# A change to a kernel

A Trainium2 kernel in Tile. Each change is traced through the code before it is run; then its result is given, and at the end why.

## The inputs

From the reference program:

~~~python
D_MODEL = 1024
BATCH = 1
SEQ = 512
DEPTH = 2
CHUNK = 64
N_MIXERS = 2
N_LAYERS_A = (DEPTH + 1) // 2
N_LAYERS_B = DEPTH // 2
A_HEADS = 8
A_HEAD_DIM = 64
A_V_DIM = 2 * A_HEAD_DIM
Q_BLOCK = 128
T5_BUCKETS = 32
T5_MAX_DIST = 1024
B_HEADS = 16
B_HEAD_DIM = D_MODEL // B_HEADS
LEFT_CHUNKS = 8
BAND = (LEFT_CHUNKS + 1) * CHUNK
MAX_REL = 256
N_EXPERTS = 16
N_GROUPS = 4
E_PER_GROUP = N_EXPERTS // N_GROUPS
TOPK_GROUPS = 1
TOP_K = 2
D_FF_EXPERT = 512
NORM_EPS = 1e-6
NEG_INF = -1e30
kernel_name = "hybrid_diffattn_chunkattn_grouped_moe"
_drawn_inputs = setup_inputs
def setup_inputs(seed: int = 0) -> dict:
    key = jax.random.key(seed)
    ks = jax.random.split(key, 24)
    D, F, E = D_MODEL, D_FF_EXPERT, N_EXPERTS
    nrm = lambda k, shape, s: jax.random.normal(k, shape, jnp.float32) * s
    gain = lambda k, shape: 1.0 + 0.02 * jax.random.normal(k, shape, jnp.float32)
    return {
        "x": nrm(ks[0], (BATCH, SEQ, D), 1.0),
        "c": nrm(ks[1], (BATCH, D), 1.0),
        "ada_w": nrm(ks[2], (DEPTH, D, 6 * D), 0.5 * D ** -0.5),
        "ada_b": nrm(ks[3], (DEPTH, 6 * D), 0.01),
        "norm_mix_g": gain(ks[4], (DEPTH, D)),
        "norm_ffn_g": gain(ks[5], (DEPTH, D)),
        "t5_bias": nrm(ks[6], (T5_BUCKETS, A_HEADS), 0.2),
        "a_w_qkv": nrm(ks[7], (N_LAYERS_A, D, 3 * D), D ** -0.5),
        "a_q_gain": gain(ks[8], (N_LAYERS_A, A_HEAD_DIM)),
        "a_k_gain": gain(ks[9], (N_LAYERS_A, A_HEAD_DIM)),
        "a_lambda": nrm(ks[10], (N_LAYERS_A, 4, A_HEAD_DIM), 0.1),
        "a_subln_g": gain(ks[11], (N_LAYERS_A, A_V_DIM)),
        "a_w_o": nrm(ks[12], (N_LAYERS_A, D, D), D ** -0.5),
        "b_w_qkv": nrm(ks[13], (N_LAYERS_B, D, 3 * D), D ** -0.5),
        "b_q_gain": gain(ks[14], (N_LAYERS_B, B_HEAD_DIM)),
        "b_k_gain": gain(ks[15], (N_LAYERS_B, B_HEAD_DIM)),
        "b_rel_bias": nrm(ks[16], (N_LAYERS_B, B_HEADS, 2 * MAX_REL + 1), 0.2),
        "b_w_o": nrm(ks[17], (N_LAYERS_B, D, D), D ** -0.5),
        "router_w": nrm(ks[18], (D, E), D ** -0.5),
        "router_bias": nrm(ks[19], (E,), 0.01),
        "moe_w_gate": nrm(ks[20], (DEPTH, E, D, F), D ** -0.5),
        "moe_w_up": nrm(ks[21], (DEPTH, E, D, F), D ** -0.5),
        "moe_w_down": nrm(ks[22], (DEPTH, E, F, D), F ** -0.5),
    }
def setup_inputs(seed=0):
    import zlib
    import numpy as np
    out = dict(_drawn_inputs(seed))
    spreads = {}
    factors = {'norm_mix_g': 4.612,
     'a_q_gain': 7.605,
     'a_k_gain': 5.93,
     'a_subln_g': 3.519,
     'b_q_gain': 8.0,
     'b_k_gain': 8.0,
     'b_rel_bias': 4.97}
    for name, (base, spread) in spreads.items():
        noise = np.random.default_rng([zlib.crc32(name.encode()), seed]).standard_normal(out[name].shape)
        drawn = base * np.exp(spread * noise) if base else spread * noise
        out[name] = __import__('jax').numpy.asarray(drawn.astype(out[name].dtype))
    for name, factor in factors.items():
        out[name] = (out[name] * factor).astype(out[name].dtype)
    return out
~~~

## The kernel

This version passes the check below. Parts that the changes do not touch are left out, as marked.

~~~python
import math
from contextlib import ExitStack
import numpy as np
import concourse.bass as bass
import concourse.tile as tile
from concourse import mybir
from concourse._compat import with_exitstack
F32 = mybir.dt.float32
F32R = mybir.dt.float32r
BF = mybir.dt.bfloat16
F16 = mybir.dt.float16
I32 = mybir.dt.int32
AF = mybir.ActivationFunctionType
OP = mybir.AluOpType
AX = mybir.AxisListType
PSUM = bass.MemoryType.PSUM
DRAM = bass.MemoryType.DRAM
D = 1024
S = 512
NT = S // 128
NE = 16
FF = 512
EPS = 1e-6
NEG = -1e30
RELW = 640
OOB = 1024.0
class Ring:
    def __init__(self, nc, pool, tag, bufs):
        self.nc, self.pool, self.tag, self.bufs = nc, pool, tag, bufs
        self.todo, self.ready, self.live = [], [], []
    def add(self, items):
        self.todo.extend(items)
        self.pump()
    def pump(self):
        while len(self.live) < self.bufs and self.todo:
            ap = self.todo.pop(0)
            t = self.pool.tile([128, 2048], F32, tag=self.tag, name=self.tag, bufs=self.bufs)
            self.nc.sync.dma_start(t.rearrange("p (a b) -> p a b", b=ap.shape[-1]), ap)
            self.ready.append(t)
            self.live.append([t, False])
    def take(self):
        return self.ready.pop(0)
    def done(self, t):
        for v in self.live:
            if v[0] is t:
                v[1] = True
        while self.live and self.live[0][1]:
            self.live.pop(0)
        self.pump()
def run_streams(streams):
    live = [[g, float(tot), 0.0] for g, tot in streams]
    while live:
        s = min(live, key=lambda v: v[2] / v[1])
        try:
            s[2] += next(s[0])
        except StopIteration:
            live.remove(s)
# ... lines 58 to 66 left out
):
    nc = tc.nc
    V, A, P, G = nc.vector, nc.scalar, nc.tensor, nc.gpsimd
    ctx.enter_context(tc.manual_schedule())
    const = ctx.enter_context(tc.tile_pool(name="const", bufs=1))
    small = ctx.enter_context(tc.tile_pool(name="small", bufs=3))
    dram = ctx.enter_context(tc.tile_pool(name="dram", bufs=1, space=DRAM))
    ringp = ctx.enter_context(tc.tile_pool(name="ring", bufs=1))
    psum = ctx.enter_context(tc.tile_pool(name="psum", bufs=1, space=PSUM))
    def bank(tag, bufs):
        return psum.tile([128, 512], F32, tag=tag, name=tag, bufs=bufs)
    def bc_row(ap, off, n):
        return bass.AP(tensor=ap.tensor, offset=ap.offset + off, ap=[[0, 128], [1, n]])
    def col(ap, off, p, n=1):
        return bass.AP(tensor=ap.tensor, offset=ap.offset + off, ap=[[n, p], [1, n]])
    def flip(b):
        v = b.rearrange("p (t i) -> p t i", i=128)
        return bass.AP(tensor=v.tensor, offset=v.offset + 127, ap=[list(v.ap[0]), list(v.ap[1]), [-1, 128]])
    bg = []
    def bg_step(n=1):
        for _ in range(n):
            if bg:
                bg.pop(0)()
    def rsqrt(n, src, scale, eps, later=False, out=None):
        m = small.tile([128, n], F32, tag="rq_m", name="rq_m")
        i = small.tile([128, n], I32, tag="rq_i", name="rq_i")
        y = small.tile([128, n], F32, tag="rq_y", name="rq_y") if out is None else out
        t = small.tile([128, n], F32, tag="rq_t", name="rq_t")
        ops = [
            lambda: V.tensor_scalar(m, src, scale, eps, op0=OP.mult, op1=OP.add),
            lambda: V.tensor_scalar(i, m.bitcast(I32), 1, None, op0=OP.logical_shift_right),
            lambda: V.tensor_scalar(y.bitcast(I32), i, -1, 0x5F3759DF, op0=OP.mult, op1=OP.add)]
        ops += 3 * [
            lambda: V.tensor_mul(t, y, m),
            lambda: V.scalar_tensor_tensor(t, t, -0.5, y, op0=OP.mult, op1=OP.mult),
            lambda: V.scalar_tensor_tensor(y, t, 1.5, y, op0=OP.add, op1=OP.mult)]
        if later:
            bg.extend(ops)
# ... lines 105 to 108 left out
    xs = const.tile([128, NT, D], F32)
    x_rows = x.rearrange("b (t p) d -> p (b t) d", p=128)
    for t in range(NT):
        nc.sync.dma_start(xs[:, t, :], x_rows[:, t, :])
    ccol = const.tile([128, 8], F32)
    G.dma_start(ccol, col(c, 0, 128, 8))
    R_A = 3
    ring = Ring(nc, ringp, "ring", R_A)
    def ada_item(l, g, j):
        return bass.AP(tensor=ada_w.tensor, offset=ada_w.offset + (l * D + j) * 6 * D + g * 2048,
                       ap=[[8 * 6 * D, 128], [2048, 1], [1, 2048]])
    def qkv_item(w, blk, q):
        return bass.AP(tensor=w.tensor, offset=w.offset + blk * D + q * 256,
                       ap=[[8 * 3 * D, 128], [3 * D, 8], [1, 256]])
    def wo_item(w, q):
        return bass.AP(tensor=w.tensor, offset=w.offset + q * 256 * D,
                       ap=[[D, 128], [128 * D, 2], [1, D]])
    BLOCKS = []
    for q in range(4):
        BLOCKS += [("qkv", 0, q), ("qkv", 1, q), ("qkv", 2, q)]
        if q == 2:
            BLOCKS.append(("wo", 0, 0))
    BLOCKS += [("wo", 0, 1), ("wo", 0, 2), ("wo", 0, 3)]
    ADA_SEQ = [(0, 1), (0, 2), (1, 0), (1, 1), (1, 2)]
    ada_list = [(l, g, j) for l, g in ADA_SEQ for j in range(8)]
    ada_after = [0, 4, 4] + [3] * 10 + [2, 0, 0]
    def w_item(l, b):
        kind, i, q = b
        if kind == "qkv":
            return qkv_item(a_w_qkv if l == 0 else b_w_qkv, i, q)
        return wo_item(a_w_o if l == 0 else b_w_o, q)
# ... lines 140 to 147 left out
    jp = const.tile([128, 128], I32)
    G.iota(jp, pattern=[[1, 128]], base=0, channel_multiplier=-1)
    ident = const.tile([128, 128], F32)
    V.tensor_scalar(ident, jp, 0.0, None, op0=OP.is_equal)
    before = const.tile([128, 128], F16)
    V.tensor_scalar(before, jp, 0.0, None, op0=OP.is_gt)
    ones_b = const.tile([128, 128], F16)
    V.memset(ones_b, 1.0)
    ones_f = const.tile([128, 1], F32)
    V.memset(ones_f, 1.0)
    slot1 = const.tile([128, 128], F16)
    G.iota(slot1, pattern=[[1, 128]], base=1, channel_multiplier=0,
           allow_small_or_imprecise_dtypes=True)
    lower = const.tile([128, 4, 4], F32)
    V.memset(lower, 0.0)
    for e in range(1, 4):
        V.memset(lower[:, e, 0:e], 1.0)
    tokid = const.tile([128, NT, NE], F32)
    G.iota(tokid, pattern=[[128, NT], [0, NE]], base=-int(OOB), channel_multiplier=1,
           allow_small_or_imprecise_dtypes=True)
    aux = const.tile([128, NT, NE, 2], F16)
    V.tensor_copy(aux[:, :, :, 0], tokid)
    rw = const.tile([128, 8, 32], F32)
    V.memset(rw, 0.0)
    rws = const.tile([128, 8, NE], F32)
    G.dma_start(rws, bass.AP(tensor=router_w.tensor, offset=router_w.offset,
                             ap=[[8 * NE, 128], [NE, 8], [1, NE]]))
    V.tensor_copy(rw[:, :, :NE], rws)
    rb = const.tile([128, NE], F32)
    G.dma_start(rb, bc_row(router_bias, 0, NE))
    gmix = const.tile([128, 2, 8], F32)
    gffn = const.tile([128, 2, 8], F32)
    for l in range(2):
        G.dma_start(gmix[:, l, :], col(norm_mix_g, l * D, 128, 8))
        G.dma_start(gffn[:, l, :], col(norm_ffn_g, l * D, 128, 8))
    qg = const.tile([128, 2, 2], F32)
    for l, (a, b) in enumerate(((a_q_gain, a_k_gain), (b_q_gain, b_k_gain))):
        for h in range(2):
            G.dma_start(qg[64 * h:64 * h + 64, l, 0:1], col(a, 0, 64))
            G.dma_start(qg[64 * h:64 * h + 64, l, 1:2], col(b, 0, 64))
    gain = const.tile([128, 2, 1], F32)
    V.scalar_tensor_tensor(gain, qg[:, :, 0:1], 0.125, qg[:, :, 1:2], op0=OP.mult, op1=OP.mult)
    lambda_init = 0.8 - 0.6 * math.exp(0.0)
    subg = const.tile([128, 128], F32)
    G.dma_start(subg, bc_row(a_subln_g, 0, 128))
    V.tensor_scalar(subg, subg, 1.0 - lambda_init, None, op0=OP.mult)
    lamb = const.tile([128, 4, 64], F32)
    G.dma_start(lamb, bc_row(a_lambda, 0, 256))
    lpr = const.tile([128, 2, 64], F32)
    lam2 = const.tile([128, 4], F32)
    V.tensor_mul(lpr[:, 0, :], lamb[:, 0, :], lamb[:, 1, :])
    V.tensor_mul(lpr[:, 1, :], lamb[:, 2, :], lamb[:, 3, :])
    V.tensor_reduce(lam2[:, 0:2], lpr, axis=AX.X, op=OP.add)
    A.activation(lam2[:, 2:4], lam2[:, 0:2], AF.Exp)
    nlam = const.tile([128, 1], F32)
    V.tensor_sub(nlam, lam2[:, 3:4], lam2[:, 2:3])
    V.tensor_scalar(nlam, nlam, -lambda_init, None, op0=OP.add)
    csil = const.tile([128, 8], F32)
    cth = const.tile([128, 8], F32)
    A.activation(cth, ccol, AF.Exp, scale=-1.0)
    V.tensor_scalar(cth, cth, 1.0, None, op0=OP.add)
    V.reciprocal(cth, cth)
    V.tensor_mul(csil, ccol, cth)
    modd = dram.tile([2, 6 * D], F32, name="modd")
    rowsA = dram.tile([8, RELW], F32, name="rowsA")
    rowsB = dram.tile([16, RELW], F32, name="rowsB")
    rset = tc.tile_pool(name="rset", bufs=1)
    with rset as rp:
        t5s = rp.tile([32, 8], F32)
        G.dma_start(t5s, t5_bias)
        oh = rp.tile([32, RELW], F32)
        G.dma_start(oh, t5_onehot)
        ra = rp.tile([8, RELW], F32)
        for o, n in ((0, 512), (512, 128)):
            b = bank("o", 1)
            P.matmul(b[0:8, :n], t5s, oh[:, o:o + n], start=True, stop=True)
            V.tensor_copy(ra[:, o:o + n], b[0:8, :n])
        G.dma_start(rowsA, ra)
        rbt = rp.tile([16, RELW], F32)
        G.dma_start(rbt[:, 256:RELW], bass.AP(tensor=b_rel_bias.tensor, offset=b_rel_bias.offset,
                                              ap=[[513, 16], [1, RELW - 256]]))
        V.tensor_copy(rbt[:, 0:256], rbt[:, 256:257].to_broadcast([16, 256]))
        G.dma_start(rowsB, rbt)
    wsp = ctx.enter_context(tc.tile_pool(name="wsp", bufs=4))
    def split_half(raw, k, scale=None, eng=V):
        s = slice(1024 * k, 1024 * k + 1024)
        hi = wsp.tile([128, 1024], F32R, tag="whi", name="whi")
        lo = wsp.tile([128, 1024], F32R, tag="wlo", name="wlo")
        if scale is not None:
            V.tensor_mul(raw[:, s], raw[:, s], scale)
        A.activation(hi, raw[:, s], AF.Copy)
        eng.tensor_sub(lo, raw[:, s], hi.bitcast(F32))
        return hi, lo
    mod_ps, adap = {}, []
    mcol = const.tile([128, 2, 4, 8], F32)
    pe_bg = []
    def cols(mr, outs):
        for k in range(2):
            cb = bank("tr", 2)
            for j in range(4):
                P.transpose(cb[0:64, 128 * j:128 * j + 128], mr[:, 4 * k + j:512:8], ident)
            for n, o, g in outs:
                for hf in range(2):
                    V.tensor_copy(o[64 * hf:64 * hf + 64, 4 * k:4 * k + 4], cb[0:64, 32 * (n + hf):512:128])
        for n, o, g in outs:
            if g is not None:
                V.scalar_tensor_tensor(o, o, 1.0, g, op0=OP.add, op1=OP.mult)
    def ada_chunk(l, g, j):
        t = ring.take()
        if j == 0:
            mod_ps[0] = bank("ada", 1)
            ab = adap[0].tile([128, 512], F32, tag="adab", name="adab", bufs=1)
            for n in range(4):
                G.dma_start(ab[32 * n:32 * n + 32, :],
                            bass.AP(tensor=ada_b.tensor,
                                    offset=ada_b.offset + l * 6 * D + g * 2048 + n * 512,
                                    ap=[[0, 32], [1, 512]]))
            mod_ps[1] = ab
        for n in range(4):
            P.matmul(mod_ps[0][32 * n:32 * n + 32, :], csil[:, j:j + 1].to_broadcast([128, 32]),
                     t[:, n * 512:n * 512 + 512], start=(j == 0), stop=(j == 7))
        ring.done(t)
        if j < 7:
            return
        mr = adap[0].tile([128, 512], F32, tag="modrow", name="modrow", bufs=1)
        V.tensor_add(mr, mod_ps[0], mod_ps[1])
        for n in ((), (0, 1), (2, 3))[g]:
            o = g * 2048 + n * 512
            G.dma_start(modd[l:l + 1, o:o + 512], mr[32 * n:32 * n + 1, :])
        outs = ([(0, mcol[:, l, 0, :], None), (2, mcol[:, l, 1, :], gmix[:, l, :])],
                [(2, mcol[:, l, 2, :], None)], [(0, mcol[:, l, 3, :], gffn[:, l, :])])[g]
        pe_bg.append(lambda: cols(mr, outs))
    ssq = const.tile([128, NT, 2], F32)
    def square(t, nb, sq):
        A.activation(sq, xs[:, t, 512 * nb:512 * nb + 512], AF.Square, accum_out=ssq[:, t, nb:nb + 1])
    def first_parts():
        raw = ring.take()
        parts = [split_half(raw, k, eng=G) for k in range(2)]
        ring.done(raw)
        return parts
    def mixer(l, on_x, before_tail, tail_side, first):
        st = ExitStack()
        att = st.enter_context(tc.tile_pool(name="att", bufs=1))
        adap.append(att)
        hst = ExitStack()
        htp = hst.enter_context(tc.tile_pool(name="htp", bufs=1, side="right"))
        hT_hi = htp.tile([128, 8, S], F32R, name="hT_hi")
        hT_lo = htp.tile([128, 8, S], F32R, name="hT_lo")
        xn = [htp.tile([128, D], F32, tag="big", name="big", bufs=4) for _ in range(NT)]
# ... lines 297 to 300 left out
        ss = small.tile([128, NT], F32, tag="ssq", name="ss")
        V.tensor_add(ss, ssq[:, :, 0], ssq[:, :, 1])
        rs = rsqrt(NT, ss, 1.0 / D, EPS)
        for t, b in enumerate(xn):
            if t % 2:
                A.activation(b, xs[:, t, :], AF.Copy, scale=rs[:, t:t + 1])
            else:
                V.tensor_scalar(b, xs[:, t, :], rs[:, t:t + 1], None, op0=OP.mult)
        if l == 0:
            for j in range(8):
                ada_chunk(0, 0, j)
            while pe_bg:
                pe_bg.pop(0)()
        state = {}
        def load_split(i):
            raw = ring.take()
            parts = []
            def piece(k):
                parts.append(split_half(raw, k, state["g1"] if BLOCKS[i][0] == "wo" else None))
                if k == 1:
                    ring.done(raw)
            return parts, piece
        cur = first or first_parts()
        state["cur"] = load_split(1)
        acc = [bank("mm", 2), bank("mm", 2), bank("s", 2), bank("s", 2)]
        raw0 = att.tile([128, NT, 256], F32, tag="g1", name="raw0", bufs=1)
        def acc_j(j):
            wh, wl = cur[j // 4]
            w = slice(256 * (j % 4), 256 * (j % 4) + 256)
            for t in range(NT):
                for i, (a, b) in enumerate(((hT_hi, wh), (hT_lo, wh), (hT_hi, wl))):
                    P.matmul(acc[t][:, :256], a[:, j, 128 * t:128 * t + 128], b[:, w],
                             start=(j == 0 and i == 0), stop=(j == 7 and i == 2))
        for j in range(8):
# ... lines 335 to 338 left out
            f = att.tile([128, 512], F32, tag="hf", name="hf", bufs=2)
            A.activation(hT_hi[:, j, :], b, AF.Identity, scale=sj, bias=bj)
            if j % 2:
                A.activation(f, b, AF.Identity, scale=sj, bias=bj)
            else:
                V.tensor_scalar(f, b, sj, bj, op0=OP.mult, op1=OP.add)
            V.tensor_sub(hT_lo[:, j, :], f, hT_hi[:, j, :].bitcast(F32))
            if j:
# ... lines 347 to 350 left out
        for t in range(NT):
            A.activation(raw0[:, t, :], acc[t][:, :256], AF.Copy)
        qkvT = {}
        Tt = {}
        oT = {}
        def load_T(p):
            if p > 7:
                return
            n = 1 if l == 0 else 2
            rows = rowsA if l == 0 else rowsB
            for i in range(n):
                t = att.tile([128, 512], F32, tag="T", name="T", bufs=4)
                G.dma_start(t, bass.AP(tensor=rows.tensor, offset=rows.offset + (n * p + i) * RELW + 1,
                                       ap=[[1, 128], [1, 512]]))
                G.memset(t[64:128, 448:512], NEG)
                Tt[p, i] = t
        def post_qk(i, q, raw):
            sq = htp.tile([128, NT, 256], F32, tag="big", name="big", bufs=4)
            A.activation(sq, raw, AF.Square)
            ss = small.tile([128, 16], F32, tag="ss", name="ss")
            bg.extend([lambda: None] * 4)
            bg.append(lambda: V.tensor_reduce(ss, sq.rearrange("p t (h d) -> p (t h) d", d=64),
                                              axis=AX.X, op=OP.add))
            r = rsqrt(16, ss, 1.0 / 64, EPS, later=True)
            v3 = raw.rearrange("p t (h d) -> p (t h) d", d=64)
            bg.append(lambda: V.tensor_mul(v3, v3, r[:, :, None].to_broadcast([128, 16, 64])))
            state["post"] = (i, q, raw)
        def main_block(n):
            kind, i, q = BLOCKS[n]
            parts, _ = state["cur"]
            nxt = load_split(n + 1) if n + 1 < len(BLOCKS) else None
            adas = []
            if l == 0:
                adas = [ada_list.pop(0) for _ in range(ada_after[n])]
# ... lines 385 to 390 left out
            def tick():
                nonlocal n_y
                n_y += 1
                bg_step(2)
                if pe_bg and n_y in (3, 5):
                    pe_bg.pop(0)()
                if side and n_y >= slots_[-len(side)] and n_y in slots_:
                    side.pop(0)()
            if kind == "qkv":
                raw = (att if i == 2 else htp).tile([128, NT, 256], F32, tag="v" if i == 2 else "big", name="raw",
# ... lines 401 to 447 left out
        def flush_post():
# ... lines 449 to 452 left out
            t_ = att.tile([128, 2, S], F32, tag="qT" if i == 0 else "kT", name="qkT", bufs=2)
# ... lines 454 to 463 left out
        def main_stream(ns):
            for n in ns:
                for k, cst in enumerate(main_block(n)):
                    yield cst
                    if k == (9 if BLOCKS[n][0] == "qkv" else 5):
                        flush_post()
        def att_stream(q):
            qT, kT, v = qkvT[q, 0], qkvT[q, 1], qkvT[q, 2]
            ohi = att.tile([128, 2, S], F32R, tag="ohi", name="ohi", bufs=2)
            olo = att.tile([128, 2, S], F32R, tag="olo", name="olo", bufs=2)
            oT[q] = (ohi, olo)
            ob = {}
            def scores(pr, qt):
                nk = 128 * (qt + 1)
                st_ = small.tile([128, 6], F32, tag="st", name="st")
# ... lines 479 to 485 left out
                for m in range(2):
                    T = Tt[2 * q + pr, 0 if l == 0 else m]
                    p = att.tile([128, 512], F32, tag="p", name="p", bufs=4)
# ... lines 489 to 496 left out
            def weigh(pr, qt, pl, st_):
# ... lines 498 to 501 left out
                if l == 0:
                    V.tensor_mul(st_[:, 5:6], st_[:, 5:6], nlam)
                    bg_step(1)
                    V.tensor_scalar(p1[:, :nk], p1[:, :nk], st_[:, 5:6], None, op0=OP.mult)
                    bg_step(1)
                    V.scalar_tensor_tensor(p0[:, :nk], p0[:, :nk], st_[:, 4:5], p1[:, :nk],
                                           op0=OP.mult, op1=OP.add)
                    return [p0]
                V.tensor_scalar(p0[:, :nk], p0[:, :nk], st_[:, 4:5], None, op0=OP.mult)
                V.tensor_scalar(p1[:, :nk], p1[:, :nk], st_[:, 5:6], None, op0=OP.mult)
                return pl
            def turn(pr, qt, pl):
                nk = 128 * (qt + 1)
                r = []
                for m, p in enumerate(pl):
                    b = bank("tr", 2)
                    for kt in range(qt + 1):
                        s = slice(128 * kt, 128 * kt + 128)
                        P.transpose(b[:, s], p[:, s], ident)
                    pT = att.tile([128, 512], F32, tag="pT", name="pT", bufs=3)
                    if m == 0:
                        A.activation(pT[:, :nk], b[:, :nk], AF.Copy)
                    else:
                        V.tensor_copy(pT[:, :nk], b[:, :nk])
                    r.append(pT)
                return r
            def values(pr, qt, pT):
                w = 128 // len(pT)
                if qt == 0:
                    ob[pr] = bank("o", 1)
                for m, p in enumerate(pT):
                    o = ob[pr][:, 128 * qt + w * m:128 * qt + w * m + w]
                    for kt in range(qt + 1):
                        P.matmul(o, p[:, 128 * kt:128 * kt + 128],
                                 v[:, kt, 128 * pr + w * m:128 * pr + w * m + w],
                                 start=(kt == 0), stop=(kt == qt))
            def finish_a(pr):
                on = att.tile([128, 4, 128], F32, tag="on", name="on", bufs=2)
                A.activation(on, ob[pr], AF.Copy)
                if l == 0:
                    s4 = small.tile([128, 4], F32, tag="s4", name="s4")
                    osq = att.tile([128, 4, 128], F32, tag="hf", name="hf", bufs=2)
# ... lines 544 to 551 left out
            def finish_b(ohi, olo, pr, on):
                bg_step(len(bg))
                b = bank("tr", 2)
                for t in range(NT):
                    P.transpose(b[:, 128 * t:128 * t + 128], on[:, t, :], ident)
                oh_ = ohi[:, pr, :].rearrange("p (t i) -> p t i", i=128)
                A.activation(oh_, flip(b), AF.Copy)
                V.tensor_sub(olo[:, pr, :].rearrange("p (t i) -> p t i", i=128), flip(b), oh_.bitcast(F32))
# ... lines 560 to 583 left out
        def att_cost():
            return 25.5
        idx = {b: n for n, b in enumerate(BLOCKS)}
        groups = []
        for q in range(4):
            groups.append([idx["qkv", i, q] for i in range(3)] + ([idx["wo", 0, 0]] if q == 2 else []))
        groups.append([idx["wo", 0, 1], idx["wo", 0, 2]])
        load_T(0)
        groups[0] = groups[0][1:]
        post_qk(0, 0, raw0)
        for n, ns in enumerate(groups):
            streams = [(main_stream(ns), 4 * 2600.0 * len(ns) * (1.25 if n == 4 else 1.0))]
            if 1 <= n <= 4:
                streams.append((att_stream(n - 1), att_cost()))
            if n == 1:
                state["g1"] = att.tile([128, D], F32, tag="g1", name="g1", bufs=1)
# ... lines 600 to 602 left out
            if n == 4:
                state["finish_b"](*state.pop("fin"))
            if n == 3:
                hst.close()
                before_tail()
        return st, main_stream([idx["wo", 0, 3]])
    def weights_items(l):
        def gu(w, e, h):
            return bass.AP(tensor=w.tensor, offset=w.offset + (l * NE + e) * D * FF + h * 4 * FF,
                           ap=[[8 * FF, 128], [FF, 4], [1, FF]])
        def dn(e, h):
            return bass.AP(tensor=moe_w_down.tensor,
                           offset=moe_w_down.offset + (l * NE + e) * D * FF + h * 2 * D,
                           ap=[[4 * D, 128], [D, 2], [1, D]])
        it = []
        for e in range(NE + 1):
# ... lines 619 to 622 left out
        slot = []
# ... lines 624 to 627 left out
    R_M, R_N = 4, 5
    first = None
    for l in range(2):
        tp, mst = ExitStack(), ExitStack()
        hs = dram.tile([S, D], F32, name=f"hs{l}")
        yb = dram.tile([2 * S, D], F32, name=f"yb{l}")
        lgps = {}
        srw = small.tile([128, NE], F32, tag="srw", name="srw", bufs=2)
        rstd = small.tile([128, NT], F32, tag="rstd", name="rstd", bufs=2)
        T = {}
        def before_tail():
            T["ring"] = Ring(nc, mst.enter_context(tc.tile_pool(name="mring", bufs=1, side="right")), "mring", R_M)
            T["p"] = tp.enter_context(tc.tile_pool(name="trans", bufs=1, side="right"))
            T["ss"] = small.tile([128, NT], F32, tag="ssx", name="ssx")
            ring.add([a for _, a, w in items if w == 0])
            T["ring"].add([a for _, a, w in items if w == 1])
            if l == 0:
                ring.add([w_item(1, b) for b in BLOCKS])
# ... lines 646 to 648 left out
        def ring_of(w):
            return (ring, T["ring"], T.get("ring2"))[w]
# ... lines 651 to 664 left out
        def on_x(t):
            p = T["p"]
            bg_step(len(bg))
            if t == 0:
                T["rwa"] = p.tile([128, 8, 32], F32, name="rwa")
# ... lines 670 to 676 left out
            hT = p.tile([128, 8, 128], F32, tag="hTr", name="hTr", bufs=1)
            h = p.tile([128, D], F32, tag="h", name="h", bufs=2)
# ... lines 679 to 688 left out
            def rows():
                A.activation(h, xs[:, t, :], AF.Copy, scale=rstd[:, t:t + 1])
                nc.sync.dma_start(hs[128 * t:128 * t + 128, :], h)
# ... lines 692 to 695 left out
            T["lsb"] = p.tile([128, 128], F32, name="lsb")
# ... lines 697 to 705 left out
        mp = mst.enter_context(tc.tile_pool(name="moe", bufs=1))
# ... lines 707 to 709 left out
        sc = rt.tile(E4, F32, name="sc")
# ... lines 711 to 713 left out
        A.activation(sc, sc, AF.Exp, scale=-1.0)
        V.tensor_scalar(sc, sc, 1.0, None, op0=OP.add)
        V.reciprocal(sc, sc)
        sel = rt.tile(E4, F32, name="sel")
        V.tensor_tensor(sel, sc, rb[:, None, :].to_broadcast(E4), op=OP.add)
        s4 = sel.rearrange("p t (g e) -> p (t g) e", e=4)
        def beats(src, n):
            sh = [128, n, 4, 4]
            gt = rt.tile(sh, F16, name=f"gt{n}")
            eq = rt.tile(sh, F16, name=f"eq{n}")
            i0, i1 = src[:, :, None, :].to_broadcast(sh), src[:, :, :, None].to_broadcast(sh)
            rk = rt.tile([128, n, 4], F32, name=f"rk{n}")
            return rk, [
                lambda: V.tensor_tensor(gt, i0, i1, op=OP.is_gt),
                lambda: V.tensor_tensor(eq, i0, i1, op=OP.is_equal),
                lambda: V.tensor_tensor(eq, eq, lower[:, None, :, :].to_broadcast(sh), op=OP.mult),
                lambda: V.tensor_add(gt, gt, eq),
                lambda: V.tensor_reduce(rk, gt, axis=AX.X, op=OP.add)]
        pr6 = rt.tile([128, 16, 6], F32, name="pr6")
        gs = rt.tile([128, NT, 4], F32, name="gs")
# ... lines 734 to 749 left out
        top = rt.tile([128, 16, 4], F32, name="top")
        V.tensor_scalar(top, rk, 2.0, None, op0=OP.is_lt)
        rg_b = rkg.rearrange("p t g -> p (t g)")[:, :, None].to_broadcast([128, 16, 4])
        Mb = rt.tile(E4, F16, name="Mb")
# ... lines 754 to 760 left out
        posm = rt.tile(E4, F32, name="posm")
        ohk = {}
        def choice(k):
            r01 = rt.tile([128, 16, 4], F32, name=f"r{k}")
            ohk[k] = rt.tile(E4, F32, name=f"oh{k}")
            V.tensor_scalar(r01, rk, float(k), None, op0=OP.is_equal)
            V.scalar_tensor_tensor(ohk[k].rearrange("p t (g e) -> p (t g) e", e=4), rg_b, 0.0, r01,
                                   op0=OP.is_equal, op1=OP.mult)
# ... lines 769 to 772 left out
        idx = rt.tile([128, NE, 2], I32, name="idx")
        oneh = {}
        def slot_rows(e):
            o = oneh[e] = mp.tile([128, NT, 128], F16, tag="oneh", name="oneh", bufs=2)
            for t in range(NT):
                V.tensor_scalar(o[:, t, :], slot1, posm[:, t, e:e + 1], None, op0=OP.is_equal)
        def slot_index(e):
            b = bank("tr", 2)
            o = oneh.pop(e)
            for t in range(NT):
                P.matmul(b[:, 0:2], o[:, t, :], aux[:, t, e, :], start=(t == 0), stop=(t == NT - 1))
            V.tensor_scalar(idx[:, e, :], b[:, 0:2], OOB, None, op0=OP.add)
        HG = 3
        hgs = [mp.tile([128, D], F32, tag="hg", name="hg", bufs=HG) for i in range(HG)]
        for t in hgs:
            G.memset(t, 0.0)
        def gather(e):
            G.indirect_dma_start(out=hgs[e % HG], out_offset=None, in_=hs,
                                 in_offset=bass.IndirectOffsetOnAxis(ap=idx[:, e, 0:1], axis=0),
                                 bounds_check=S - 1, oob_is_err=False)
        scats = []
        def scatter(e, y):
            s = G.indirect_dma_start(out=yb, out_offset=bass.IndirectOffsetOnAxis(ap=idx[:, e, 1:2], axis=0),
                                     in_=y, in_offset=None, bounds_check=2 * S - 1, oob_is_err=False)
            for o in scats:
                tc.declare_no_dep(s.ins, o.ins, reason="each row is written by one expert")
            scats.append(s)
# ... lines 800 to 808 left out
        cmax = rt.tile([128, 1], F32, name="cmax")
        V.tensor_reduce(cmax, b2[:, 0:NE], axis=AX.X, op=OP.max)
        flag = rt.tile([1, 1], I32, name="flag")
        V.tensor_copy(flag, cmax[0:1, :])
        g2 = mp.tile([128, D], F32, name="g2")
        G.dma_start(g2, bc_row(modd, l * 6 * D + 5 * D, D))
        w12 = rt.tile([128, 3, NT], F32, name="w12")
        wt = rt.tile(E4, F32, name="wt")
        PAIR = (NE - 2, NE - 1)
        wsl = rt.tile([128, 2], F32, name="wsl")
        spread = {}
        def gate_weights():
            choice(0)
            for k in range(2):
                V.tensor_mul(wt, sc, ohk[k])
                V.tensor_reduce(w12[:, k, :], wt, axis=AX.X, op=OP.add)
            V.tensor_add(w12[:, 2, :], w12[:, 0, :], w12[:, 1, :])
            V.reciprocal(w12[:, 2, :], w12[:, 2, :])
            for k in range(2):
                V.tensor_mul(w12[:, k, :], w12[:, k, :], w12[:, 2, :])
        def pair_rows(e):
            o = mp.tile([128, NT, 128], F32, tag="oneh32", name="oneh32")
            for t in range(NT):
                V.tensor_scalar(o[:, t, :], slot1, posm[:, t, e:e + 1], None, op0=OP.is_equal)
            w = rt.tile([128, 2, NT], F32, tag="wpair", name="wpair")
            for k in range(2):
                V.tensor_mul(w[:, k, :], ohk[k][:, :, e], w12[:, k, :])
            V.tensor_add(w[:, 0, :], w[:, 0, :], w[:, 1, :])
            oneh[e] = o, w
        def pair_weight(e):
            o, w = oneh[e]
            b = bank("tr", 2)
            for t in range(NT):
                P.matmul(b[:, 0:1], o[:, t, :], w[:, 0, t:t + 1], start=(t == 0), stop=(t == NT - 1))
            i = e - PAIR[0]
            V.tensor_copy(wsl[:, i:i + 1], b[:, 0:1])
        def pair_cols(e):
            o, _ = oneh.pop(e)
            b = bank("tr", 2)
            for t in range(NT):
                P.transpose(b[:, 128 * t:128 * t + 128], o[:, t, :], ident)
            spread[e] = mp.tile([128, NT, 128], F32R, name=f"spread{e - PAIR[0]}")
            A.activation(spread[e], b, AF.Copy)
        hgT, gps, ups, he, heT = {}, {}, {}, {}, {}
        def turned(src, k, n):
            b = bank("tr", 2)
            for j in range(4):
                P.transpose(b[:, 128 * j:128 * j + 128], src[:, 4 * k + j:n * 128:n], ident)
            return b
        def t_rows(src, k, f):
            b = turned(src, k, 8)
            for j in range(4):
                A.activation(f[:, j, :], b[:, 128 * j:128 * j + 128], AF.Identity,
                             scale=mcol[:, l, 3, 4 * k + j:4 * k + j + 1],
                             bias=mcol[:, l, 2, 4 * k + j:4 * k + j + 1])
        def t_parts(src):
            hi = mp.tile([128, 8, 128], F32R, tag="hgTh", name="hgTh")
            lo = mp.tile([128, 8, 128], F32R, tag="hgTl", name="hgTl")
            for k in range(2):
                s = slice(4 * k, 4 * k + 4)
                f = mp.tile([128, 4, 128], F32, tag="hgTf", name="hgTf")
                t_rows(src, k, f)
                A.activation(hi[:, s, :], f, AF.Copy)
                V.tensor_sub(lo[:, s, :], f, hi[:, s, :].bitcast(F32))
            return hi, lo
        def t_mid(src, pool):
            d = pool.tile([128, 4, 128], F32, tag="heT", name="heT")
            A.activation(d, turned(src, 0, 4), AF.Copy)
            return d
        def three(o, lh, ll, wh, wl, first, last):
            for i, (a, b) in enumerate(((lh, wh), (ll, wh), (lh, wl))):
                P.matmul(o, a, b, start=(first and i == 0), stop=(last and i == 2))
        def half(lhs, tag):
            b = bank(tag, 2)
            for k in range(4):
                wh, wl = split_q.pop(0)
                for j in range(2):
                    w = slice(512 * j, 512 * j + 512)
                    three(b, lhs[0][:, 2 * k + j, :], lhs[1][:, 2 * k + j, :], wh[:, w], wl[:, w],
                          k == 0 and j == 0, k == 3 and j == 1)
                split_next()
            return b
        def act1(g, pool):
            t = pool.tile([128, FF], F32, tag="th", name="th", bufs=2 if pool is mp else 1)
            A.activation(t, g, AF.Tanh, scale=0.5)
            V.scalar_tensor_tensor(t, t, 1.0, g, op0=OP.add, op1=OP.mult)
            return t
        def act2(t, u, pool):
            V.scalar_tensor_tensor(t, t, 0.5, u, op0=OP.mult, op1=OP.mult)
            return t
        def evac_y(banks, pool):
            y = pool.tile([128, D], F32, tag="y", name="y", bufs=2 if pool is mp else 1)
            for nb in range(2):
                s = slice(512 * nb, 512 * nb + 512)
                V.tensor_mul(y[:, s], banks[nb], g2[:, s])
            return y
        def overflow():
            cv = nc.values_load(flag[0:1, 0:1], min_val=0, max_val=S)
            with tc.If(cv > 128):
                with tc.tile_pool(name="ovf", bufs=1, side="right") as op_:
                    pe4 = op_.tile([128, NT], F32, name="pe4")
                    ax4 = op_.tile([128, NT, 2], F16, name="ax4")
                    ps4 = op_.tile([128, NT], F32, name="ps4")
                    oho = op_.tile([128, NT, 128], F16, name="oho")
                    hgo = op_.tile([128, D], F32, name="hgo")
                    ixo = op_.tile([128, 2], I32, name="ixo")
                    G.memset(hgo, 0.0)
                    with tc.For_i(0, NE, 1) as ev:
# ... lines 917 to 920 left out
                        def chunk(i, h):
                            n = 2 if i == 2 else 4
                            w = op_.tile([128, 2048], F32, tag="wo", name="wo", bufs=2)
                            w = w.rearrange("p (a b) -> p a b", a=n)
                            nc.sync.dma_start(w, wsrc[i][:, n * h:n * h + n, :])
                            return w
                        for s in range(1, NT):
# ... lines 928 to 937 left out
                            hTo = op_.tile([128, 8, 128], F32, tag="hTo", name="hTo")
# ... lines 939 to 958 left out
        def add_rows():
            cp = cst.enter_context(tc.tile_pool(name="comb", bufs=1, side="right"))
            for t in range(NT):
                for k in range(2):
                    y = cp.tile([128, D], F32, name=f"yc{t}{k}")
                    nc.sync.dma_start(y, yb[k * S + 128 * t:k * S + 128 * t + 128, :])
                    bg.append(lambda t=t, k=k, y=y: add(t, k, y))
        def add(t, k, y):
            if k == 0:
                V.scalar_tensor_tensor(xs[:, t, :], y, w12[:, k, t:t + 1], xs[:, t, :], op0=OP.mult, op1=OP.add)
            else:
                A.activation(y, y, AF.Copy, scale=w12[:, k, t:t + 1])
                G.tensor_add(xs[:, t, :], xs[:, t, :], y)
        TILES = [(t, nb) for nb in range(2) for t in range(NT)]
        ysplit, cb = {}, {}
        def split_y(e, banks):
            i = e - PAIR[0]
            y = mp.tile([128, D], F32, tag="y", name="y", bufs=2)
            hi = wsp.tile([128, D], F32R, tag="whi", name="whi")
            lo = wsp.tile([128, D], F32R, tag="wlo", name="wlo")
# ... lines 979 to 986 left out
        def combine(e, tiles):
            for c in tiles:
                t, nb = c
                if e == PAIR[0]:
                    n = TILES.index(c) // 2
                    cb[c] = bank(("mm", "s", "tr", "o" if c == TILES[6] else "ada")[n], 2 if n < 3 else 1)
                for k in range(2):
                    P.matmul(cb[c], spread[e][:, t, :], ysplit[e][k][:, 512 * nb:512 * nb + 512],
                             start=(e == PAIR[0] and k == 0), stop=(e == PAIR[1] and k == 1))
        def next_slots(e):
# ... lines 997 to 1002 left out
            if e == 2:
                z = mp.tile([128, D], F32, tag="y", name="z", bufs=2)
# ... lines 1005 to 1012 left out
        T["ring2"] = Ring(nc, rst.enter_context(tc.tile_pool(name="mring2", bufs=1, side="right")), "mring2", R_N)
        T["ring2"].add([a for _, a, w in items if w == 2])
        hgT[0] = t_parts(hgs[0])
        for e in range(NE + 1):
# ... lines 1017 to 1027 left out
            if e:
                f = t_mid(he.pop(e - 1), mp)
                heT[e - 1] = [f]
                if e - 1 not in PAIR:
                    hi = mp.tile([128, 2, 128], F32R, tag="heTh", name="heTh")
                    lo = mp.tile([128, 2, 128], F32R, tag="heTl", name="heTl")
# ... lines 1034 to 1075 left out
        for c in TILES:
# ... lines 1077 to 1080 left out
            if l == 0:
                square(t, nb, mp.tile([128, 512], F32, tag="th", name="sq", bufs=2))
# ... lines 1083 to 1086 left out
def _t5_onehot():
    rel = np.arange(RELW) - S
    nb, mx = 16, 8
    n = np.abs(rel)
    nf = np.maximum(n, 1).astype(np.float32)
    large = mx + (np.log(nf / np.float32(mx)) / np.float32(math.log(1024 / mx)) * np.float32(nb - mx)).astype(np.int32)
    b = np.where(rel > 0, nb, 0) + np.where(n < mx, n, np.minimum(large, nb - 1))
    return (np.arange(32)[:, None] == b[None, :]).astype(np.float32)
_INS = ["x", "c", "ada_w", "ada_b", "norm_mix_g", "norm_ffn_g", "t5_bias",
# ... lines 1096 to 1098 left out
_OUTS = [((1, S, D), "float32")]
def kernel(**inputs):
# ... lines 1101 to 1107 left out
    for name in _INS + ["t5_onehot"]:
        a = np.ascontiguousarray(ins[name])
        arrays[f"in_{name}_dram"] = a
        args.append(nc.dram_tensor(f"in_{name}_dram", a.shape, mybir.dt.from_np(a.dtype),
                                   kind="ExternalInput").ap())
    for i, (shape, dtype) in enumerate(_OUTS):
        args.append(nc.dram_tensor(f"out_{i}_dram", shape, mybir.dt.from_np(np.dtype(dtype)),
# ... lines 1115 to 1120 left out
~~~

## The check

Each version is built for the chip and then run in the instruction-level simulator with its race detector on. The run must end, and the outputs must be finite and agree with the reference within bounds. A version can fail by a data race, a semaphore race, a deadlock, NaN or inf, wrong values, a read of memory that it has not written, or a refusal by the build. The simulator fills memory that was never written with NaN and refuses most reads of bytes that still belong to an earlier tile. Tile gives a tile its slot at its first write; tiles of one tag take their slots in the order in which the code first writes them, while other ready work may be reordered; a deadlock over slots is found when the kernel is built.

## Change 1, to the kernel above

~~~diff
--- before.py
+++ after.py
@@ -108,10 +108,16 @@
         return y
     xs = const.tile([128, NT, D], F32)
     x_rows = x.rearrange("b (t p) d -> p (b t) d", p=128)
+    ccol = const.tile([128, 8], F32)
+    nc.sync.dma_start(ccol, col(c, 0, 128, 8))
     for t in range(NT):
         nc.sync.dma_start(xs[:, t, :], x_rows[:, t, :])
-    ccol = const.tile([128, 8], F32)
-    G.dma_start(ccol, col(c, 0, 128, 8))
+    csil = const.tile([128, 8], F32)
+    cth = const.tile([128, 8], F32)
+    A.activation(cth, ccol, AF.Exp, scale=-1.0)
+    V.tensor_scalar(cth, cth, 1.0, None, op0=OP.add)
+    V.reciprocal(cth, cth)
+    V.tensor_mul(csil, ccol, cth)
     R_A = 3
     ring = Ring(nc, ringp, "ring", R_A)
     def ada_item(l, g, j):
@@ -167,9 +173,11 @@
            allow_small_or_imprecise_dtypes=True)
     aux = const.tile([128, NT, NE, 2], F16)
     V.tensor_copy(aux[:, :, :, 0], tokid)
+    rset = ExitStack()
+    rp = rset.enter_context(tc.tile_pool(name="rset", bufs=1))
     rw = const.tile([128, 8, 32], F32)
     V.memset(rw, 0.0)
-    rws = const.tile([128, 8, NE], F32)
+    rws = rp.tile([128, 8, NE], F32)
     G.dma_start(rws, bass.AP(tensor=router_w.tensor, offset=router_w.offset,
                              ap=[[8 * NE, 128], [NE, 8], [1, NE]]))
     V.tensor_copy(rw[:, :, :NE], rws)
@@ -191,9 +199,9 @@
     subg = const.tile([128, 128], F32)
     G.dma_start(subg, bc_row(a_subln_g, 0, 128))
     V.tensor_scalar(subg, subg, 1.0 - lambda_init, None, op0=OP.mult)
-    lamb = const.tile([128, 4, 64], F32)
+    lamb = rp.tile([128, 4, 64], F32)
     G.dma_start(lamb, bc_row(a_lambda, 0, 256))
-    lpr = const.tile([128, 2, 64], F32)
+    lpr = rp.tile([128, 2, 64], F32)
     lam2 = const.tile([128, 4], F32)
     V.tensor_mul(lpr[:, 0, :], lamb[:, 0, :], lamb[:, 1, :])
     V.tensor_mul(lpr[:, 1, :], lamb[:, 2, :], lamb[:, 3, :])
@@ -202,17 +210,10 @@
     nlam = const.tile([128, 1], F32)
     V.tensor_sub(nlam, lam2[:, 3:4], lam2[:, 2:3])
     V.tensor_scalar(nlam, nlam, -lambda_init, None, op0=OP.add)
-    csil = const.tile([128, 8], F32)
-    cth = const.tile([128, 8], F32)
-    A.activation(cth, ccol, AF.Exp, scale=-1.0)
-    V.tensor_scalar(cth, cth, 1.0, None, op0=OP.add)
-    V.reciprocal(cth, cth)
-    V.tensor_mul(csil, ccol, cth)
     modd = dram.tile([2, 6 * D], F32, name="modd")
     rowsA = dram.tile([8, RELW], F32, name="rowsA")
     rowsB = dram.tile([16, RELW], F32, name="rowsB")
-    rset = tc.tile_pool(name="rset", bufs=1)
-    with rset as rp:
+    with rset:
         t5s = rp.tile([32, 8], F32)
         G.dma_start(t5s, t5_bias)
         oh = rp.tile([32, RELW], F32)
@@ -252,31 +253,59 @@
         for n, o, g in outs:
             if g is not None:
                 V.scalar_tensor_tensor(o, o, 1.0, g, op0=OP.add, op1=OP.mult)
-    def ada_chunk(l, g, j):
-        t = ring.take()
-        if j == 0:
-            mod_ps[0] = bank("ada", 1)
-            ab = adap[0].tile([128, 512], F32, tag="adab", name="adab", bufs=1)
-            for n in range(4):
-                G.dma_start(ab[32 * n:32 * n + 32, :],
-                            bass.AP(tensor=ada_b.tensor,
-                                    offset=ada_b.offset + l * 6 * D + g * 2048 + n * 512,
-                                    ap=[[0, 32], [1, 512]]))
-            mod_ps[1] = ab
+    def ada_bias(l, g):
+        ab = adap[0].tile([128, 512], F32, tag="adab", name="adab", bufs=1)
         for n in range(4):
-            P.matmul(mod_ps[0][32 * n:32 * n + 32, :], csil[:, j:j + 1].to_broadcast([128, 32]),
-                     t[:, n * 512:n * 512 + 512], start=(j == 0), stop=(j == 7))
-        ring.done(t)
-        if j < 7:
-            return
+            G.dma_start(ab[32 * n:32 * n + 32, :],
+                        bass.AP(tensor=ada_b.tensor, offset=ada_b.offset + l * 6 * D + g * 2048 + n * 512,
+                                ap=[[0, 32], [1, 512]]))
+        return ab
+    def ada_rows(l, g, ps, ab):
         mr = adap[0].tile([128, 512], F32, tag="modrow", name="modrow", bufs=1)
-        V.tensor_add(mr, mod_ps[0], mod_ps[1])
+        V.tensor_add(mr, ps, ab)
         for n in ((), (0, 1), (2, 3))[g]:
             o = g * 2048 + n * 512
             G.dma_start(modd[l:l + 1, o:o + 512], mr[32 * n:32 * n + 1, :])
         outs = ([(0, mcol[:, l, 0, :], None), (2, mcol[:, l, 1, :], gmix[:, l, :])],
                 [(2, mcol[:, l, 2, :], None)], [(0, mcol[:, l, 3, :], gffn[:, l, :])])[g]
         pe_bg.append(lambda: cols(mr, outs))
+    def ada_first():
+        ps, ab = bank("ada", 1), ada_bias(0, 0)
+        for j in range(8):
+            t = ring.take()
+            for n in range(4):
+                P.matmul(ps[32 * n:32 * n + 32, :], csil[:, j:j + 1].to_broadcast([128, 32]),
+                         t[:, n * 512:n * 512 + 512], start=(j == 0), stop=(j == 7))
+            ring.done(t)
+        ada_rows(0, 0, ps, ab)
+    def ada_chunk(l, g, j):
+        t = ring.take()
+        if j == 0:
+            while mod_ps.get("open"):
+                pe_bg.pop(0)()
+            mod_ps["open"] = True
+            mod_ps[0] = adap[0].tile([128, 2048], F32, tag="adas", name="adas", bufs=1)
+        acc, cj = mod_ps[0], csil[:, j:j + 1]
+        v, g_ = slice(0, 1024), slice(1024, 2048)
+        if j == 0:
+            V.tensor_scalar(acc[:, v], t[:, v], cj, None, op0=OP.mult)
+            G.tensor_scalar(acc[:, g_], t[:, g_], cj, None, op0=OP.mult)
+        else:
+            V.scalar_tensor_tensor(acc[:, v], t[:, v], cj, acc[:, v], op0=OP.mult, op1=OP.add)
+            G.tensor_scalar(t[:, g_], t[:, g_], cj, None, op0=OP.mult)
+            G.tensor_add(acc[:, g_], acc[:, g_], t[:, g_])
+        ring.done(t)
+        if j < 7:
+            return
+        ab = ada_bias(l, g)
+        def total():
+            ps = bank("ada", 1)
+            for n in range(4):
+                P.matmul(ps[32 * n:32 * n + 32, :], ones_f.to_broadcast([128, 32]),
+                         acc[:, 512 * n:512 * n + 512], start=True, stop=True)
+            mod_ps["open"] = False
+            ada_rows(l, g, ps, ab)
+        pe_bg.append(total)
     ssq = const.tile([128, NT, 2], F32)
     def square(t, nb, sq):
         A.activation(sq, xs[:, t, 512 * nb:512 * nb + 512], AF.Square, accum_out=ssq[:, t, nb:nb + 1])
@@ -307,10 +336,8 @@
             else:
                 V.tensor_scalar(b, xs[:, t, :], rs[:, t:t + 1], None, op0=OP.mult)
         if l == 0:
-            for j in range(8):
-                ada_chunk(0, 0, j)
-            while pe_bg:
-                pe_bg.pop(0)()
+            ada_first()
+            pe_bg.pop(0)()
         state = {}
         def load_split(i):
             raw = ring.take()
@@ -359,7 +386,7 @@
             n = 1 if l == 0 else 2
             rows = rowsA if l == 0 else rowsB
             for i in range(n):
-                t = att.tile([128, 512], F32, tag="T", name="T", bufs=4)
+                t = att.tile([128, 512], F32, tag="T", name="T", bufs=2 + 2 * l)
                 G.dma_start(t, bass.AP(tensor=rows.tensor, offset=rows.offset + (n * p + i) * RELW + 1,
                                        ap=[[1, 128], [1, 512]]))
                 G.memset(t[64:128, 448:512], NEG)
@@ -518,7 +545,7 @@
                     for kt in range(qt + 1):
                         s = slice(128 * kt, 128 * kt + 128)
                         P.transpose(b[:, s], p[:, s], ident)
-                    pT = att.tile([128, 512], F32, tag="pT", name="pT", bufs=3)
+                    pT = att.tile([128, 512], F32, tag="pT", name="pT", bufs=2 + l)
                     if m == 0:
                         A.activation(pT[:, :nk], b[:, :nk], AF.Copy)
                     else:
@@ -595,7 +622,7 @@
             streams = [(main_stream(ns), 4 * 2600.0 * len(ns) * (1.25 if n == 4 else 1.0))]
             if 1 <= n <= 4:
                 streams.append((att_stream(n - 1), att_cost()))
-            if n == 1:
+            if n == 2:
                 state["g1"] = att.tile([128, D], F32, tag="g1", name="g1", bufs=1)
                 G.dma_start(state["g1"], bc_row(modd, l * 6 * D + 2 * D, D))
             run_streams(streams)
~~~

### Trace

1. Hunks in order.
 - `ccol` moves to `nc.sync` ahead of the `xs` loads; the `csil`/`cth` block moves up.
 - `rset` becomes an ExitStack opened earlier; `rws`, `lamb`, `lpr` move from `const` to `rp`.
 - `ada_chunk` splits into `ada_bias`, `ada_rows`, `ada_first` and a chunk that accumulates in a new SBUF tile `adas` [128,2048]; a deferred `total()` uses PSUM tag `ada`.
 - The mixer calls `ada_first()` and pops one closure.
 - `T` has 2+2*l slots, `pT` has 2+l.
 - The `g1` load moves from n==1 to n==2.

2. `csil`. `nc.sync.dma_start(ccol, col(c, 0, 128, 8))` writes c[8p+j] to partition p, column j. Exp, +1, reciprocal and multiply follow in data order, so each write of `cth` and `csil` precedes its reader. Nothing between the old and new places writes these names. Tile tracks the ACT and DVE accesses and adds their waits.

3. `rset`. Do `rws`, `lamb`, `lpr` outlive the pool? Their last readers are `V.tensor_copy(rw[:, :, :NE], rws)`, `V.tensor_mul(lpr[:, 1, :], lamb[:, 2, :], lamb[:, 3, :])` and `V.tensor_reduce(lam2[:, 0:2], lpr, ...)`, all before `with rset:` ends. `rw` and `lam2` stay in `const`. `with rset:` on an ExitStack closes `rp` on leaving, and `wsp` opens afterwards. `const` tiles are still created while `rp` is open; `const` already grew after `small`, `ringp` and `psum` opened, so its size is not fixed by the next pool's opening.

4. Space, l = 0. `adas` takes 2048*4 = 8192 B per partition. `T` drops from 4 to 2 slots of 2048 B, saving 4096; `pT` from 3 to 2, saving 2048. `const` loses 512+1024+512 = 2048. The net is 8192-8192 = 0 B. At l = 1 no chunk remains, so `adas` is not made there, and `T`, `pT` return to 4 and 3. The transient growth of `rset` precedes `wsp` and `att`.

5. `ada_first`. `adap.append(att)` precedes it, so `adap[0]` exists. Eight `ring.take()` calls match the eight (0,0) items. Each j runs four matmuls to quadrants 32n..32n+31, with start at j=0 and stop at j=7. The Trainium skill's PSUM page gives the zero region as bank × written quadrants, so the four groups do not clear each other. `ada_rows` pushes one closure, `cols`, and `pe_bg.pop(0)()` runs it. `total` is not pushed here and `open` stays unset, so one pop suffices and `mcol[:,0,0:2]` is filled before the scale and bias reads.

6. Chunk arithmetic. At j=0, `V.tensor_scalar(acc[:, v], ...)` writes columns 0..1023 and `G.tensor_scalar(acc[:, g_], ...)` writes 1024..2047, so all of `acc` is initialised. At j=4 the DVE does t*cj+acc on its half; GpSimd scales t in place and adds. The halves are disjoint. GpSimd then reads what GpSimd wrote, on the same partitions, and Tile carries the dependency. All operands are fp32 in SBUF, so GpSimd's ban from PSUM is not touched. `ring.done(t)` comes after the in-place write, and Tile orders the refill DMA into that slot behind both engines' accesses.

7. `total()`. `ones_f.to_broadcast([128, 32])` is [128,32] stationary, `acc[:, 512*n:...]` is 512 wide; the output is 32 rows by 512, one bank. Each n has start and stop in its own quadrant. Summing over p and j gives c[8p+j]-weighted rows, as `ada_item` lays out with stride 8*6D and offset j. `ones_f` is fp32, set by `V.memset`. Methods are already called directly on tiles (`y.bitcast(I32)`, `t.rearrange`); `to_broadcast` on an unsliced tile is new but of that kind. `ab` row block n carries bias offset n*512, matching.

8. Can a new `adas` overwrite the old before `total` reads it? Chunk totals after blocks 1, 2, 3, 4, 5 are 4, 8, 11, 14, 17. Group (0,1) ends in block 2, and (0,2) starts in block 3. `while mod_ps.get("open"): pe_bg.pop(0)()` emits a `total` that is still pending before the new tile's first write. Block 5 holds j=7 of (0,2) and j=0 of (1,0): the loop drains `total`, which is already queued, so the list cannot be empty. `open` goes False inside `total`. `cols` stays queued FIFO ahead of any later `total`, so `modrow` is read before the next `V.tensor_add(mr, ps, ab)`. `adab` is filled at j=7, after the previous `total` read it.

9. `ada` bank. It is taken inside `total` and read by `tensor_add` immediately after, instead of being held for eight chunks. No new wait cycle appears: matmuls need `acc`, made by DVE and GpSimd instructions emitted earlier.

10. `g1`. Its source is `modd` columns 2D..3D, written by (0,1), now in `total`. `tick` pops at `n_y in (3, 5)`, so `total` is emitted in block 2 or block 3 at the latest. The old place, n==1, would precede block 3; the new place follows blocks 3 to 5. Does a reader come earlier? `state["g1"]` is used when `BLOCKS[i][0] == "wo"`; index 9 is first, loaded by `main_block(8)` in group 2, after the n==2 DMA. Block 5 loads only index 6, a qkv. `raw0`, sharing the `g1` slot, belongs to group 0's post step.

11. `T` with 2 slots. At l = 0 `n = 1` per p, so 2 slots hold two p; at l = 1 two tiles per p in 4 slots hold two p. The depth is equal. Apart from the printed `load_T(0)`, the call site is in left-out lines of `att_stream`.

12. `pT` with 2 slots. One tile per turn at l = 0 permits one turn ahead. At l = 1, 3 slots for two tiles per turn permit less than two full turns, with the same functions. A schedule two turns ahead would already stop at l = 1: the fourth tile would wait on `values` queued behind transposes waiting for `tr`. So depth one fits. The call order itself is left out.

13. End of layer 0. Group (1,2) reaches 40 chunks in block 13. `total` and then `cols` need two pops; block 14 offers ticks 3 and 5, and block 15 more while `st` is still open. The tick count of a wo block is left out (`main_block`); its six or more yields make this plausible. `modd` columns 5D of layer 1 are read far later.

14. Forecast. No fault was found in the printed lines. The riskiest access is the reuse of the single `adas` slot across groups, closed by `while mod_ps.get("open")`; next is the `g1` read of `modd`, closed by its move to n==2. Residual risk lies in the hidden `att_stream` order and wo ticks. The version is expected to pass.

Verdict before the run: it passes the check (chance of passing: 86 in 100).

### Result

The version passed the check.

## Why change 1 passed

A near version deadlocked:

~~~text
DeadlockException: Deadlock detected!
Tile adas_2191 (needed by I-2193, InstTensorScalarPtr from kernel.py::289) is waiting for a slot of tag 'adas' (without tag= or offset=, a tile's tag is its name) of pool 'att' (bufs=1); all of that tag's slots are held by adas_1568.
Tile ring_2194 (needed by I-2195, InstDMACopy from kernel.py::38) is waiting for a slot of tag 'ring' (without tag= or offset=, a tile's tag is its name) of pool 'ring' (bufs=3); all of that tag's slots are held by ring_1997, ring_2114, ring_2145.
If the tiles on a line above must be live at the same time, raise bufs= for their tag or give some of them another tag.
  line 1139, in kernel: with _tile.TileContext(nc) as tc:
~~~

From that version to this one:

~~~diff
--- before.py
+++ after.py
@@ -282,4 +282,7 @@
         t = ring.take()
         if j == 0:
+            while mod_ps.get("open"):
+                pe_bg.pop(0)()
+            mod_ps["open"] = True
             mod_ps[0] = adap[0].tile([128, 2048], F32, tag="adas", name="adas", bufs=1)
         acc, cj = mod_ps[0], csil[:, j:j + 1]
@@ -301,4 +304,5 @@
                 P.matmul(ps[32 * n:32 * n + 32, :], ones_f.to_broadcast([128, 32]),
                          acc[:, 512 * n:512 * n + 512], start=True, stop=True)
+            mod_ps["open"] = False
             ada_rows(l, g, ps, ab)
         pe_bg.append(total)
@@ -619,5 +623,5 @@
             if 1 <= n <= 4:
                 streams.append((att_stream(n - 1), att_cost()))
-            if n == 1:
+            if n == 2:
                 state["g1"] = att.tile([128, D], F32, tag="g1", name="g1", bufs=1)
                 G.dma_start(state["g1"], bc_row(modd, l * 6 * D + 2 * D, D))
~~~

The change makes the adaLN sum wait in one SBUF slot: `adas` has `bufs=1`, and its last reader, the matmuls in `total()`, is deferred through `pe_bg`. The next group's first chunk writes a new `adas`. The rule, from the checker's description and the message: a tile waits for its slot until the old tile's readers are done, so with a single slot and each engine's order fixed by `manual_schedule`, readers that would be queued behind work waiting for the write must come earlier in the code than the write.

`while mod_ps.get("open"): pe_bg.pop(0)()` ensures it. `open` is set when an accumulator starts and cleared only inside `total()`, so any pending sum is emitted before the new tile's first write. The list cannot run empty, because the previous group's j=7 has already appended `total`.

The near version lacks these lines. Its message shows `adas_2191`, needed by an `InstTensorScalarPtr`, waiting while `adas_1568` holds the only slot; the ring's three slots are then held as well. The likely point is block 5, where j=7 of (0,2) and j=0 of (1,0) are both taken; `tick` pops `pe_bg` only at `n_y in (3, 5)`, so no pop need fall between them.

The move of `g1` to `n == 2` keeps its read of `modd` after the deferred write; the near version stopped before showing whether the old place failed.

On a chip. No chip run of this version is shown, and a pass in the simulator leaves that open.

The trace in hindsight. The forecast was right. Step 8 decided it: it names the draining loop, and the near version's message shows the slot conflict that the loop prevents. The message does not name the block, so block 5 stays an inference.

Step 10 holds: the load is issued before `run_streams(streams)`, so at n==1 it precedes block 3, and at n==2 it follows blocks 3 to 5 and precedes group 2.

Step 9's "No new wait cycle appears" is thinly argued, and the pass settles it for this build. Steps 11 and 12 rested on the unprinted call order in `att_stream`, step 13 on unprinted ticks of `main_block`; the pass settles that the slots suffice and the values agree.

To carry over. When a single-slot tile's last read is moved into a deferred closure, check that the closure is emitted before the next tile of that tag is first written, above all where one block both ends a group and begins the next.
